# A change to a kernel

A Trainium2 kernel in raw Bass. Each change is traced through the code before it is run; then its result is given, and at the end why.

## The inputs

From the reference program:

~~~python
D_MODEL = 1024
BATCH = 1
SEQ = 1024
DEPTH = 2
HEAD_DIM = 64
BRANCH_WIDTH = D_MODEL
A_Q_HEADS = BRANCH_WIDTH // HEAD_DIM
A_KV_HEADS = 2
A_WINDOW = 128
B_Q_HEADS = BRANCH_WIDTH // HEAD_DIM
B_KV_HEADS = 4
B_PAIRS = ((128, 1), (512, 4), (2048, 16))
N_GROUPS = len(B_PAIRS)
BLOCK = 128
ROT_DIM = HEAD_DIM // 4
ROPE_THETA = 500000.0
EPS = 1e-6
N_MIXERS = 2
N_A = (DEPTH + 1) // 2
N_B = DEPTH // 2
A_COLS = (A_Q_HEADS + 2 * A_KV_HEADS) * HEAD_DIM + BRANCH_WIDTH
B_GROUP_COLS = (B_Q_HEADS + 2 * B_KV_HEADS) * HEAD_DIM
B_COLS = N_GROUPS * B_GROUP_COLS + BRANCH_WIDTH
SCALE = HEAD_DIM ** -0.5
GRID_W = 64
CTX_LEN = 256
N_HEADS = 8
KV_HEADS = 2
GROUP = N_HEADS // KV_HEADS
HEAD_DIM_2 = D_MODEL // N_HEADS
Q_DIM = N_HEADS * HEAD_DIM_2
KV_DIM = KV_HEADS * HEAD_DIM_2
AXIS_DIM = HEAD_DIM_2 // 2
AXIS_PAIRS = AXIS_DIM // 2
ROPE_THETA_2 = 10000.0
Q_BLOCK = 128
ATTN_SCALE = 1.0 / math.sqrt(HEAD_DIM_2)
POOL_WINDOWS = (2, 4, 8, 16)
D_FF = 2816
CONV_W = 3
def setup_inputs(seed=0):
    out = dict(first_inputs(seed))
    for name, value in second_inputs(seed + 1).items():
        if name != "x":
            out[name + "_2"] = value
    return out
def setup_inputs(seed=0):
    import zlib
    import numpy as np
    out = dict(_drawn_inputs(seed))
    spreads = {}
    factors = {'norm_a': 8.0,
     'q_gain_a': 8.0,
     'k_gain_a': 8.0,
     'sinks_a': 8.0,
     'norm_b': 8.0,
     'q_gain_b': 8.0,
     'k_gain_b': 8.0,
     'g_pre_mix_2': 30.28,
     'g_post_ffn_2': 23.6,
     'g_q_2': 64.0,
     'g_k_2': 64.0,
     'b_pool_2': 200.0,
     'pool_scale_2': 200.0,
     'conv_b_2': 200.0,
     'c_2': 2.736,
     'ctx_2': 8.0,
     'c_ctx_2': 8.0,
     'b_mod_2': 8.0,
     'g_post_mix_2': 50.023,
     'g_pre_ffn_2': 8.0,
     'w_qkv_2': 8.0,
     'w_o_2': 8.0,
     'w_pool_2': 8.0,
     'w_up_2': 2.721,
     'conv_w_2': 2.99,
     'w_down_2': 2.721}
    for name, (base, spread) in spreads.items():
        noise = np.random.default_rng([zlib.crc32(name.encode()), seed]).standard_normal(out[name].shape)
        drawn = base * np.exp(spread * noise) if base else spread * noise
        out[name] = __import__('jax').numpy.asarray(drawn.astype(out[name].dtype))
    for name, factor in factors.items():
        out[name] = (out[name] * factor).astype(out[name].dtype)
    return out
~~~

## The kernel

This version passes the check below. Parts that the changes do not touch are left out, as marked.

~~~python
from contextlib import ExitStack
import numpy as np
import concourse.bass as bass
from concourse import mybir
F32 = mybir.dt.float32
F32R = mybir.dt.float32r
ALU = mybir.AluOpType
ACT = mybir.ActivationFunctionType
AX_X = mybir.AxisListType.X
P = 128
D = 1024
KT = D // P
# ... lines 13 to 27 left out
FT = 2816 // P
DFF = 2816
class Count:
    made = []
    def __init__(self, nc, ctx, name):
        self.sem, self.base = ctx.enter_context(nc.semaphore(name)), 0
        Count.made.append(self)
    def at(self, n):
        return self.base + n
    def passed(self, n):
        self.base += n
class Core:
    def __init__(self, nc, ctx):
        self.nc, self.ctx, self.n = nc, ctx, 0
# ... lines 42 to 53 left out
        self.sums = Count(nc, ctx, "sums")
# ... lines 55 to 92 left out
        self.up_used = Count(nc, ctx, "up_used")
        self.down_hi = Count(nc, ctx, "down_hi")
        self.down_lo = Count(nc, ctx, "down_lo")
# ... lines 96 to 125 left out
        self.pooled_act = Count(nc, ctx, "pooled_act")
        self.pooled_dve = Count(nc, ctx, "pooled_dve")
        self.mixed = Count(nc, ctx, "mixed")
        self.mixed_squared = Count(nc, ctx, "mixed_squared")
        self.mixed_mean = Count(nc, ctx, "mixed_mean")
        self.mixed_rstd = Count(nc, ctx, "mixed_rstd")
        self.mixed_scaled = Count(nc, ctx, "mixed_scaled")
        self.x_next = Count(nc, ctx, "x_next")
        self.n_squared = Count(nc, ctx, "n_squared")
        self.n_mean = Count(nc, ctx, "n_mean")
        self.n_rstd = Count(nc, ctx, "n_rstd")
        self.n_rows = Count(nc, ctx, "n_rows")
        self.n_turned = Count(nc, ctx, "n_turned")
        self.n_columns = Count(nc, ctx, "n_columns")
        self.n_high = Count(nc, ctx, "n_high")
        self.n_low = Count(nc, ctx, "n_low")
        self.n_columns_dve = Count(nc, ctx, "n_columns_dve")
        self.combined = Count(nc, ctx, "combined")
        self.combined_high = Count(nc, ctx, "combined_high")
        self.combined_low = Count(nc, ctx, "combined_low")
        self.combined_low_dve = Count(nc, ctx, "combined_low_dve")
        self.weight_sums = Count(nc, ctx, "weight_sums")
        self.products = Count(nc, ctx, "products")
        self.parts_act = Count(nc, ctx, "parts_act")
        self.parts_dve = Count(nc, ctx, "parts_dve")
        self.bias_high = Count(nc, ctx, "bias_high")
        self.bias_rows = Count(nc, ctx, "bias_rows")
        self.pool_ready = Count(nc, ctx, "pool_ready")
        self.row_vectors = Count(nc, ctx, "row_vectors")
        self.post_row = Count(nc, ctx, "post_row")
        self.pre_rows = Count(nc, ctx, "pre_rows")
        self.constants = Count(nc, ctx, "constants")
        self.mod_landed0 = Count(nc, ctx, "mod_landed0")
        self.mod_landed1 = Count(nc, ctx, "mod_landed1")
        self.mod_landed2 = Count(nc, ctx, "mod_landed2")
        self.mod_used = Count(nc, ctx, "mod_used")
        self.mod_sums = Count(nc, ctx, "mod_sums")
        self.mod_turned = Count(nc, ctx, "mod_turned")
        self.mod_reduced = Count(nc, ctx, "mod_reduced")
        self.beside0 = Count(nc, ctx, "beside0")
        self.beside1 = Count(nc, ctx, "beside1")
        self.x_kept = Count(nc, ctx, "x_kept")
        self.early0 = Count(nc, ctx, "early0")
        self.early1 = Count(nc, ctx, "early1")
        self.early2 = Count(nc, ctx, "early2")
        self.early3 = Count(nc, ctx, "early3")
        self.gates0 = Count(nc, ctx, "gates0")
        self.gates1 = Count(nc, ctx, "gates1")
        self.weights_dve = Count(nc, ctx, "weights_dve")
        self.weighed = Count(nc, ctx, "weighed")
        self.earlier_pool = Count(nc, ctx, "earlier_pool")
        self.folded = Count(nc, ctx, "folded")
        self.normed = Count(nc, ctx, "normed")
        self.gated = Count(nc, ctx, "gated")
        self.values_high = Count(nc, ctx, "values_high")
        self.values_low = Count(nc, ctx, "values_low")
        self.first_query = Count(nc, ctx, "first_query")
        self.one_over = Count(nc, ctx, "one_over")
# ... lines 184 to 189 stand in the diff
        for c, base in zip(Count.made, mark):
            c.base = base
    def sb(self, stack, name, shape, dt=F32):
        self.n += 1
# ... lines 194 to 199 stand in the diff
    def __init__(self, core, st, w, chunk0=0, at=None):
        self.core, self.w, self.chunk0, self.cw = core, w, chunk0, w.shape[3]
        if at is None:
            self.raw = core.sb(st, "w_raw", [P, self.HALVES, KT // self.HALVES, self.cw])
            self.hi = core.sb(st, "w_hi", [P, self.RING, self.cw], F32R)
            self.lo = core.sb(st, "w_lo", [P, self.RING, self.cw], F32R)
        else:
            row, place = 4 * self.cw, core.nc.alloc_sbuf_tensor_at
            core.n += 1
            self.raw = place(f"w_raw_{core.n}", [P, self.HALVES, KT // self.HALVES, self.cw], F32, offset=at)
            self.hi = place(f"w_hi_{core.n}", [P, self.RING, self.cw], F32R, offset=at + KT * row)
            self.lo = place(f"w_lo_{core.n}", [P, self.RING, self.cw], F32R, offset=at + (KT + self.RING) * row)
    def load(self, sp, c, h):
        KH = KT // self.HALVES
        sp.dma_start(self.raw[:, h], self.w[self.chunk0 + c, :, h * KH:(h + 1) * KH, :])\
          .then_inc((self.core.raw0, self.core.raw1)[h].sem, 16)
    def split(self, pool, c, k, raws=0, highs=0):
        core, KH = self.core, KT // self.HALVES
        h, s = k // KH, k % self.RING
        if k % KH == 0:
            landed = (core.raw0, core.raw1)[h]
            pool.wait_ge(landed.sem, landed.at(raws + 16 * (c + 1)))
            pool.nop(nofuse=True)
        pool.tensor_copy(self.hi[:, s], self.raw[:, h, k % KH]).then_inc(core.high.sem, 1)
        pool.wait_ge(core.high.sem, core.high.at(highs + c * KT + k + 1))
        pool.nop(nofuse=True)
        pool.tensor_tensor(self.lo[:, s], self.raw[:, h, k % KH], self.hi[:, s].bitcast(F32), ALU.subtract)\
            .then_inc(core.split.sem, 1)
    def first_loads(self, sp):
        for h in range(self.HALVES):
            self.load(sp, 0, h)
    def split_one(self, pool, k):
        core = self.core
        pool.wait_ge(core.raw0.sem, core.raw0.at(16))
        pool.nop(nofuse=True)
        raw, hi, lo = (x.rearrange("p o n -> p (o n)") for x in
                       (self.raw[:, 0, bass.ds(k, 1)], self.hi[:, bass.ds(k, 1)], self.lo[:, bass.ds(k, 1)]))
        pool.tensor_copy(hi, raw).then_inc(core.high.sem, 1)
        pool.wait_ge(core.high.sem, core.high.at(k + 1))
        pool.nop(nofuse=True)
        pool.tensor_tensor(lo, raw, hi.bitcast(F32), ALU.subtract).then_inc(core.split.sem, 1)
    def first_splits(self, pool, done=0):
        for k in range(done, self.RING):
            self.split(pool, 0, k)
def mixer_out(core, T, unsplit, old, weights, X, modulation, context):
    nc, (t_hi, t_lo), ps = core.nc, T, core.ps
    KH, CHUNKS, RING = KT // weights.HALVES, 2, weights.RING
    EARLY = 10
    modulation.SLOTS = 2
    with ExitStack() as st:
        modulation.buffers(st)
        assert nc.sbuf_base <= context.at
        with nc.Block() as block:
            @block.sync
            def _(sp):
                modulation.load(sp, 0)
                context.load_rows(sp)
                modulation.load(sp, 1)
                for k in range(2):
# ... lines 259 to 303 left out
            def _(dve):
                def add(c):
                    cols = slice(512 * c, 512 * c + 512)
# ... lines 307 to 376 left out
    at = (i % 4) * 2 * P + i // 4
# ... lines 378 to 380 left out
        self.core, self.source = core, source
    def buffers(self, st, tiles):
        core = self.core
        self.tiles = tiles
# ... lines 385 to 392 left out
        core = self.core
# ... lines 394 to 398 left out
        core, ss, rs = self.core, self.ss[:, s:s + 1], self.rs[:, s:s + 1]
# ... lines 400 to 410 left out
        core = self.core
# ... lines 412 to 416 left out
        core = self.core
# ... lines 418 to 420 left out
def turn(core, tiles, stage, T=None, scale=None, shift=None, plain=None, ahead=None, kept=None):
# ... lines 422 to 425 left out
        tmp = core.sb(st, "columns", [P, 2, KT, P])
# ... lines 427 to 524 left out
        self.tiles = tiles
# ... lines 526 to 539 left out
class Group:
    def __init__(self, dilation, first, prev, gain, rotary, masks, drams, result=None, earlier=None, gate=None, sink=None, row_factors=None):
# ... lines 542 to 545 left out
        self.dilation, self.first, self.final = dilation, first, result is None
        self.result, self.earlier, self.gate = (None if rows is None else self.by_tiles(rows) for rows in (result, earlier, gate))
# ... lines 548 to 557 left out
    def columns(self, out, u, t):
        features = slice(2 * u, 2 * u + 2) if isinstance(u, int) else bass.ds(2 * u, 2)
# ... lines 560 to 564 left out
        self.core, self.w, self.raw = core, w, raw
# ... lines 566 to 569 left out
        core = self.core
# ... lines 571 to 574 left out
        core = self.core
# ... lines 576 to 581 left out
def mixer(core, T, w, groups, masks, columns, unit_tiles, ahead=None, by_fours=None):
# ... lines 583 to 602 left out
    with ExitStack() as st:
# ... lines 604 to 636 left out
        def pt_bank(half):
            return core.ps[:, 5 + half, :].rearrange("p (h c k) -> p h c k", h=2, c=2)
# ... lines 639 to 651 left out
        def walk(eng, step):
# ... lines 653 to 655 left out
                    def at(stage, t=t, i=i):
                        lag = LAG[stage]
                        if isinstance(i, int) and not 0 <= i - lag < ITEMS:
                            return None
                        group = cur if t >= lag else before
                        if group is None:
                            return None
                        return At(i - lag, (t - lag) % TILES, group, u if t >= lag else u - 1)
# ... lines 664 to 668 left out
            for n, group in enumerate(() if SHARED else groups):
# ... lines 670 to 690 left out
        with nc.Block() as block:
            @block.sync
            def _(sp):
                KH = KT // 2
                def load(u, h):
                    cols = slice(0, UCOLS if not SHARED or u % 2 == 0 else QUAD * HD)
                    sp.dma_start(raw[:, h * KH:(h + 1) * KH, cols], w[u, :, h * KH:(h + 1) * KH, cols]).then_inc((core.raw0, core.raw1)[h].sem, 16)
                def step(sp, at, t, i, u, more):
# ... lines 699 to 702 left out
                    if t in (0, KH) and more:
# ... lines 704 to 707 left out
                        elif has_two_more(u, more):
# ... lines 709 to 744 left out
            def _(pool):
                def split(u, k):
                    cols = slice(0, UCOLS if not SHARED or u % 2 == 0 else QUAD * HD)
# ... lines 748 to 752 left out
                def step(pool, at, t, i, u, more):
                    if more:
                        if t % (KT // 2) == 0:
                            half = (core.raw0, core.raw1)[t // (KT // 2)]
                            pool.wait_ge(half.sem, half.at(u * 16 + 32))
# ... lines 758 to 762 left out
                    elif ahead and isinstance(u, int) and u == NG * UNITS - 1 and 3 <= t < 3 + ahead.RING:
# ... lines 764 to 825 left out
            def _(pe):
# ... lines 827 to 843 left out
                def score(a):
# ... lines 845 to 847 left out
                    for h in range(QUAD):
                        rows = slice(h % 2 * HD, h % 2 * HD + HD)
# ... lines 850 to 852 left out
                def turn(a):
# ... lines 854 to 860 left out
                    elif a.g.final and not (isinstance(a.i, int) and a.i - 5 < FINAL):
# ... lines 862 to 864 left out
                def step(pe, at, t, i, u, more):
# ... lines 866 to 877 left out
                    if a:
                        pe.wait_ge(core.probs.sem, core.probs.at(4 * a.i + 4))
                        for half in range(2):
                            out = (core.probs_t_dve, core.probs_t_act)[half]
                            pe.wait_ge(out.sem, out.at(a.i + 1))
                            for n in range(2):
                                for c in a.slots:
                                    last = nc.tensor.transpose(pt_bank(half)[:, n, c], pr[:, a.par, 2 * half + n, c], core.ident[:])
# ... lines 886 to 1003 left out
            def _(dve):
# ... lines 1005 to 1015 left out
                for n, g in enumerate(groups):
# ... lines 1017 to 1134 left out
    for c, each, more in ((core.split, 1, 0), (core.high, 1, -KT), (core.acc, 1, 0), (core.acc_used_act, 1, 1), (core.sq, 1, 0),
                          (core.sums, 1, 0), (core.rstd, 1, 0), (core.rot_dve, 1, 0), (core.links_pool, 2, 0), (core.rot_pool, 2, 0), (core.scores, 1, 0), (core.least, 4, 4), (core.probs, 4, 0),
                          (core.probs_t, 2, 4), (core.probs_t_dve, 1, 1), (core.probs_t_act, 1, 1), (core.pv, 1, 2),
                          (core.heads_out, 1, 1), (core.kq_out_dve, 1, 0), (core.raw0, 2, 0), (core.raw1, 2, 0)):
# ... lines 1139 to 1166 left out
def latent_attention(core, q, columns, first, rotary, kT_hi, kT_lo, v, v_low, ahead, first_columns, columns_of_first_head):
# ... lines 1168 to 1177 left out
    with ExitStack() as st:
# ... lines 1179 to 1189 left out
        total = core.sb(st, "sums", [P, 4])
# ... lines 1191 to 1193 left out
        with nc.Block() as block:
# ... lines 1195 to 1219 left out
            def _(pe):
# ... lines 1221 to 1229 left out
                def scores(pe, n, t, h, first=False):
# ... lines 1231 to 1233 left out
                    for part, (a, b) in enumerate(PARTS):
# ... lines 1235 to 1246 left out
                def turn_probs(pe, n, h, factors_of):
                    pe.wait_ge(core.probs.sem, core.probs.at(n + 1))
                    for g in range(3):
                        for x, kt in enumerate(GROUPS[g]):
# ... lines 1251 to 1255 left out
                def out(pe, p, j, half):
                    if half == 0:
# ... lines 1258 to 1263 left out
                    for kt in HALF_KEYS[half]:
# ... lines 1265 to 1269 left out
                    if half == 1:
# ... lines 1271 to 1293 left out
                for half in range(2):
                    out(pe, p, QH2 // 2 - 1, half)
# ... lines 1296 to 1298 left out
            def _(pool):
# ... lines 1300 to 1332 left out
                def tile(pool, t, first, more):
                    for h in range(QH2):
# ... lines 1335 to 1343 left out
                        elif not more:
# ... lines 1345 to 1471 left out
class Combined:
    def __init__(self, core, base):
        self.core = core
# ... lines 1475 to 1479 left out
    def moving(self, part, q, k, pairs=slice(0, PAIRS)):
# ... lines 1481 to 1496 left out
class FeedForward:
# ... lines 1498 to 1501 left out
    def __init__(self, core, combined, base, x_at, y, w_up, w_down, conv, hidden_dram, tail):
        self.core, self.combined, self.y, self.w_up, self.w_down = core, combined, y, w_up, w_down
# ... lines 1504 to 1508 left out
        self.sums = place("up_sums", [P, 3, QUARTER], F32, base + SUMS_AT)
# ... lines 1510 to 1516 left out
        self.down_hi = [high[:, 0], high[:, 1], place("down_high_last", [P, D], F32R, base + LAST_AT)[:]]
        self.down_lo = [low[:, 0], low[:, 1], place("down_low_last", [P, D], F32R, base + LAST_AT + RKB)[:]]
        self.h_raw = place("hidden_columns", [P, 2, 512], F32, base + RAW_AT + 6 * RKB)
        high, low = (place(name, [P, 2, 512], F32R, base + LO0_AT + at * RKB) for name, at in (("hidden_high", 0), ("hidden_low", 1)))
        last = place("hidden_last", [P, 2, 512], F32R, base + LAST_AT + 2 * RKB)
        self.h_hi = [high[:, 0], high[:, 1], last[:, 0]]
        self.h_lo = [low[:, 0], low[:, 1], last[:, 1]]
        self.stored = (core.stored0, core.stored1)
        self.downs = (core.raw2, core.raw3)
    def walk(self, eng, step):
        step(eng, 0, 0)
        step(eng, 1, 1)
        with eng.Fori(1, FT // 2 - 1) as i:
            step(eng, 2 * i, 0)
            step(eng, 2 * i + 1, 1)
        step(eng, FT - 2, 0)
        step(eng, FT - 1, 1)
    def final(self, f):
        return isinstance(f, int) and f == FT - 1
# ... lines 1536 to 1543 left out
    def sync(self, sp):
        core, combined, cv, stored, final = self.core, self.combined, self.cv, self.stored, self.final
# ... lines 1546 to 1553 left out
        sp.wait_ge(core.up_lo.sem, core.up_lo.at(3 * FT))
        sp.wait_ge(core.products.sem, core.products.at(7 * (FT - 1)))
# ... lines 1556 to 1558 left out
        sp.wait_ge(core.stored0.sem, core.stored0.at(8 * FT - 16))
        sp.wait_ge(core.stored1.sem, core.stored1.at(8 * FT - 16))
        load(0, 0, 0)
        load(0, 1, 1)
        sp.wait_ge(core.hidden.sem, core.hidden.at(FT))
        sp.dma_start(self.hidden_dram[FT - 1], cv[:, 1]).then_inc(core.stored1.sem, 16)
        def down(h, f, s):
            if h == 0 and isinstance(f, int) and f == FT - 2:
                sp.wait_ge(core.stored0.sem, core.stored0.at(8 * FT))
            if h == 0 and final(f):
                sp.wait_ge(core.stored1.sem, core.stored1.at(8 * FT))
            if h == 1 or not isinstance(f, int) or f > 1:
                sp.wait_ge(core.down_lo.sem, core.down_lo.at(2 * (h * FT + f) - 2))
                load(h, f, s)
        self.walk(sp, lambda sp, f, s: down(0, f, s))
        for f in range(FT):
# ... lines 1575 to 1579 left out
        core = self.core
# ... lines 1581 to 1586 left out
        core = self.core
# ... lines 1588 to 1594 left out
        core = self.core
# ... lines 1596 to 1600 left out
    def gpsimd(self, pool):
        core = self.core
# ... lines 1603 to 1608 left out
        for f in range(FT):
# ... lines 1610 to 1613 left out
        core = self.core
# ... lines 1615 to 1622 left out
        core = self.core
# ... lines 1624 to 1632 left out
        core = self.core
# ... lines 1634 to 1637 left out
    def scalar(self, act):
        core, gate, val, cv, bank, final, high = self.core, self.gate, self.val, self.cv, self.bank, self.final, self.high
        conv, stored, downs = self.conv, self.stored, self.downs
        def split(h, f, s):
            n = h * FT + f
# ... lines 1643 to 1646 left out
            elif to < 2:
                need(act, core.up_used, FT - 1 if isinstance(f, int) and n == FT else n - 1 - h)
            act.activation(self.down_hi[to], self.down_raw[:, s], ACT.Copy).then_inc(core.down_hi.sem, 1)
            act.activation(self.h_hi[to], self.h_raw[:, s], ACT.Copy).then_inc(core.down_hi.sem, 1)
# ... lines 1651 to 1679 left out
        def down(h, f, s):
            if not final(f):
                split(h, f + 1, 1 - s)
            elif h == 0:
                split(1, 0, 0)
        for h in range(2):
            if h == 0:
                self.walk(act, lambda act, f, s: down(0, f, s))
            else:
                for f in range(FT):
# ... lines 1690 to 1697 left out
        core = self.core
# ... lines 1699 to 1703 left out
        core = self.core
# ... lines 1705 to 1717 left out
    def vector(self, dve):
        core, gate, val, cv, bank, final = self.core, self.gate, self.val, self.cv, self.bank, self.final
        conv, TOK = self.conv, TILES * P
        w0, w2 = (lambda f: conv[:, 0, bass.ds(f, 1)]), (lambda f: conv[:, 2, bass.ds(f, 1)])
        def split(h, f, s):
            n = h * FT + f
            to = self.slot(h, f, s)
            dve.wait_ge(core.down_hi.sem, core.down_hi.at(2 * n + 1))
            dve.tensor_tensor(self.down_lo[to], self.down_raw[:, s], self.down_hi[to].bitcast(F32), ALU.subtract).then_inc(core.down_lo.sem, 1)
            dve.wait_ge(core.down_hi.sem, core.down_hi.at(2 * n + 2))
            dve.tensor_tensor(self.h_lo[to], self.h_raw[:, s], self.h_hi[to].bitcast(F32), ALU.subtract).then_inc(core.down_lo.sem, 1)
# ... lines 1729 to 1764 left out
        def down(h, f, s):
            if not final(f):
                split(h, f + 1, 1 - s)
            elif h == 0:
                split(1, 0, 0)
        for h in range(2):
            if h == 0:
                self.walk(dve, lambda dve, f, s: down(0, f, s))
            else:
                for f in range(FT):
                    down(1, f, f % 2)
                    core.enter(self.tail.mark)
                    self.tail.vector_early(dve, f)
                    core.enter(self.mark)
            for b in range(1, 0 if h and self.tail.TAKES_SUMS else 8, 2):
                dve.wait_ge(core.acc.sem, core.acc.at(8 * h + b + 1))
                dve.tensor_copy(self.y[:, 4 * h + b // 2, 512:D], core.ps[:, b, :]).then_inc(core.acc_used_dve.sem, 1)
    def product(self, n, s, first, last):
        nc, (w, z, b, start, _) = self.core.nc, self.ORDER[n]
        out, again = self.bank(s, b)[:, first * P:last * P], {} if start and first == 0 else {"skip_group_check": True}
        for k in range(4):
            a_hi, a_lo = self.hi[s][:, w, k], self.lo[s][:, w, k]
            z_hi, z_lo = (self.combined.moving(part, z, k, slice(first, last)) for part in range(2))
            nc.tensor.matmul(out, a_hi, z_hi, start=(start and k == 0 and first == 0), stop=False, **again)
            nc.tensor.matmul(out, a_hi, z_lo, start=False, stop=False, **again)
            done = nc.tensor.matmul(out, a_lo, z_hi, start=False, stop=(k == 3), **again)
        return done
    def first_half(self, pe, n):
        core = self.core
        core.enter(self.mark)
        pe.wait_ge(core.up_lo.sem, core.up_lo.at(self.ORDER[n][4]))
        self.product(n, 0, 0, PAIRS // 2)
    def tensor(self, pe):
        core, nc, final = self.core, self.core.nc, self.final
        h_hi, h_lo, down_hi, down_lo = self.h_hi, self.h_lo, self.down_hi, self.down_lo
        def first_step(pe):
            for n in self.FIRST_ORDER:
                if n == 0:
                    pe.wait_ge(core.n_low.sem, core.n_low.at(-1))
                elif n == 1:
                    pe.wait_ge(core.combined_low_dve.sem, core.combined_low_dve.at(0))
                elif n == 2:
                    pe.wait_ge(core.combined_low.sem, core.combined_low.at(0))
                elif n == 3:
                    pe.wait_ge(core.parts_act.sem, core.parts_act.at(1))
                elif n == 4:
                    pe.wait_ge(core.parts_dve.sem, core.parts_dve.at(1))
                elif n == 5:
                    pe.wait_ge(core.n_low.sem, core.n_low.at(0))
                    pe.wait_ge(core.parts_act.sem, core.parts_act.at(2))
                pe.wait_ge(core.up_lo.sem, core.up_lo.at(self.ORDER[n][4]))
                self.product(n, 0, PAIRS // 2 if n in self.HALVED else 0, PAIRS).then_inc(core.products.sem, 1)
        def step(pe, f, s):
            if isinstance(f, int) and f == 0:
                return first_step(pe)
            for n, (w, z, b, start, part) in enumerate(self.ORDER):
                pe.wait_ge(core.up_lo.sem, core.up_lo.at(3 * f + part))
                if n == 0:
                    need(pe, core.parts_act, 3 * f - 3)
                elif start:
                    need(pe, core.parts_dve, 5 * f - 10 + (2, 3, 5)[b - 1])
                elif b == 1:
                    pe.wait_ge(core.parts_dve.sem, core.parts_dve.at(5 * f + 1))
                else:
                    pe.wait_ge(core.parts_act.sem, core.parts_act.at(3 * f + (1, 0, 2)[b]))
                self.product(n, s, 0, PAIRS).then_inc(core.products.sem, 1)
        self.walk(pe, step)
        for h in range(2):
            def down(pe, f, s):
                begin, end = isinstance(f, int) and f == 0, final(f)
# ... lines 1835 to 1840 stand in the diff
                        pe.wait_ge(core.parts_dve.sem, core.parts_dve.at(5 * (FT - 1 + b // 4)))
                    if begin and h == 1:
                        used = (core.acc_used_act, core.acc_used_dve)[b % 2]
                        pe.wait_ge(used.sem, used.at(b // 2 + 1))
                    out, t, cols = core.ps[:, b, :], slice((b // 2) * P, (b // 2) * P + P), slice((b % 2) * 512, (b % 2) * 512 + 512)
                    for to in (0, 2) if h == 1 and end else (s,):
                        nc.tensor.matmul(out, h_hi[to][:, t], down_hi[to][:, cols], start=begin, stop=False)
                        nc.tensor.matmul(out, h_hi[to][:, t], down_lo[to][:, cols], start=False, stop=False)
                        last = nc.tensor.matmul(out, h_lo[to][:, t], down_hi[to][:, cols], start=False, stop=(end and to == self.slot(h, f, s)))
                    if end:
                        last.then_inc(core.acc.sem, 1)
                if not end:
                    last.then_inc(core.up_used.sem, 1)
            self.walk(pe, down)
    def passed(self):
        core = self.core
        for c, n in ((core.raw0, 16 * FT), (core.up_hi, 3 * FT), (core.up_lo, 3 * FT), (core.weight_sums, 4 * FT), (core.products, 7 * FT),
# ... lines 1858 to 1863 stand in the diff
    def __init__(self, core, base, w):
        self.core, self.w = core, w
        core.n += 1
        at = core.nc.alloc_sbuf_tensor_at
        self.raw = at(f"out_raw_{core.n}", [P, 2, KT // 2, 512], F32, offset=base)
        K = RKB // 4
        self.first = at(f"out_split_first_{core.n}", [P, 2, 4, 512], F32R, offset=base + 168 * K)
        self.rest_high = at(f"out_high_rest_{core.n}", [P, 4, 512], F32R, offset=base + 140 * K)
        self.rest_low = at(f"out_low_rest_{core.n}", [P, 3, 512], F32R, offset=base + 148 * K)
        self.last_low = at(f"out_low_last_{core.n}", [P, 512], F32R, offset=base + 184 * K)
    def high(self, k):
        return self.first[:, 0, k] if k < 4 else self.rest_high[:, k - 4]
    def low(self, k):
        return self.first[:, 1, k] if k < 4 else self.rest_low[:, k - 4] if k < KT - 1 else self.last_low[:]
    def load(self, sp, c, h):
        sp.dma_start(self.raw[:, h], self.w[c, :, 4 * h:4 * h + 4, :]).then_inc((self.core.raw0, self.core.raw1)[h].sem, 16)
    def split(self, pool, c, k):
        core, n = self.core, c * KT + k
        if k % 4 == 0:
            landed = (core.raw0, core.raw1)[k // 4]
            pool.wait_ge(landed.sem, landed.at(16 * c + 16))
            pool.nop(nofuse=True)
        pool.tensor_copy(self.high(k), self.raw[:, k // 4, k % 4]).then_inc(core.high.sem, 1)
        pool.wait_ge(core.high.sem, core.high.at(n + 1))
        pool.nop(nofuse=True)
        pool.tensor_tensor(self.low(k), self.raw[:, k // 4, k % 4], self.high(k).bitcast(F32), ALU.subtract).then_inc(core.split.sem, 1)
    def first_loads(self, sp):
        for h in range(2):
            self.load(sp, 0, h)
class OutProjection:
    SLOTS = TILES + 2
    SPLIT_EARLY = KT // 2
    def __init__(self, core, base, X, kept, factor_row, scale, shift, weights, ahead):
        self.core, self.X, self.kept, self.weights, self.combined = core, X, kept, weights, ahead.combined
        self.factor_row, self.scale, self.shift, self.ahead = factor_row, scale, shift, ahead
        at, K = core.nc.alloc_sbuf_tensor_at, RKB // 4
        self.first_columns = at("out_first_columns", [P, TILES, 2, P], F32R, offset=base + 154 * K)
        self.T = at("out_columns", [P, TILES, 2, KT, P], F32R, offset=base + 48 * K)
        self.tmp = [at(f"out_normed_columns{j}", [P, 2, 2, QUARTER], F32, offset=base + K * a) for j, a in enumerate((34, 76, 90, 140))]
        self.old = [at(f"out_old_rows{m}", [P, D], F32, offset=base + K * a) for m, a in enumerate((28, 42, 48, 52, 56, 60, 64, 84))]
        self.nrows = at("out_normed_rows", [P, 2, D], F32, offset=base + RAW_AT)
        self.factor = at("out_factor", [P, D], F32, offset=base + SUMS_AT)
        stats = core.stats[:, 0:6 * TILES].rearrange("p (n m) -> p n m", m=TILES)
        self.ss, self.rs = stats[:, 0:3], stats[:, 3:5]
    def tile_at(self, i, lag):
        m = i - lag
        return m if 0 <= m < TILES else None
    def own(self, j):
        t = self.tmp[j]
        return t[:, 0, 0], t[:, 0, 1], t[:, 1, 0], t[:, 1, 1]
    def whole(self, j):
        return self.tmp[j][:].rearrange("p m h n -> p (m h n)")
    def landed(self, eng, m):
        ready = (self.core.ready0, self.core.ready1)[m % 2]
        eng.wait_ge(ready.sem, ready.at(16 * (m // 2) + 16))
    def projected(self, eng, m):
        eng.wait_ge(self.core.acc.sem, self.core.acc.at(TILES + m + 1))
    def turn_bank(self, m):
        return 6 if m == TILES - 1 else 2 if m % 2 else 4
    def first_weights_split(self, eng):
        core = self.core
# ... lines 1925 to 1928 left out
        core, weights = self.core, self.weights
# ... lines 1930 to 1952 left out
        core, rs, weights = self.core, self.rs, self.weights
# ... lines 1954 to 1971 left out
    def scalar(self, act):
        core, X, T, ps = self.core, self.X, self.T, self.core.ps
        columns = X[:].rearrange("p m (k t) -> p k m t", t=P)
# ... lines 1975 to 2006 left out
        def high(m):
# ... lines 2008 to 2012 left out
            elif m >= 4:
# ... lines 2014 to 2055 left out
        for part in range(2):
            combined_high(3, part)
    def vector(self, dve):
        core, X, T, rs, ps = self.core, self.X, self.T, self.rs, self.core.ps
        columns = X[:].rearrange("p m (k t) -> p k m t", t=P)
        for n, k in enumerate((*range(1, KT), 0)):
# ... lines 2062 to 2123 left out
        for part in range(2):
# ... lines 2125 to 2129 left out
        for part in range(2):
            combined(3, part)
        combined_low(2, 1)
        for part in range(2):
            combined_low(3, part)
    def tensor(self, pe):
        core, nc, ps, T, weights = self.core, self.core.nc, self.core.ps, self.T, self.weights
# ... lines 2137 to 2198 left out
        core, n = self.core, TILES
# ... lines 2200 to 2208 left out
class Final:
    TAKES_SUMS = True
    def __init__(self, core, base, X, kept, factor_row, out):
        self.core, self.X, self.kept, self.factor_row, self.out = core, X, kept, factor_row, out
        at = core.nc.alloc_sbuf_tensor_at
# ... lines 2214 to 2217 left out
    def sync_early(self, sp, f):
        core = self.core
# ... lines 2220 to 2224 left out
        if f >= FT - EARLY:
            self.store(sp, f - (FT - EARLY))
    def store(self, sp, m):
        core = self.core
        sp.wait_ge(core.x_new.sem, core.x_new.at(m + 1))
        sp.dma_start(self.out[0, m * P:(m + 1) * P, :], self.X[:, m]).then_inc(core.loads.sem, 16)
    def sync(self, sp):
        core = self.core
# ... lines 2233 to 2235 left out
        for half in range(2):
            cols = slice(512 * half, 512 * half + 512)
            sp.wait_ge(core.x_new.sem, core.x_new.at(TILES + half))
# ... lines 2239 to 2244 left out
        core = self.core
# ... lines 2246 to 2265 left out
        core, rs = self.core, self.rs
# ... lines 2267 to 2276 left out
        core, y = self.core, self.X[:, m]
# ... lines 2278 to 2287 left out
    def vector(self, dve):
        core, X = self.core, self.X
        dve.wait_ge(core.ready1.sem, core.ready1.at(16 * (TILES - EARLY)))
        for m in range(EARLY, TILES):
# ... lines 2292 to 2295 left out
            for cols in (slice(0, D),) if m < TILES - 1 else (slice(0, 512), slice(512, D)):
# ... lines 2297 to 2301 left out
        core, n = self.core, TILES
# ... lines 2303 to 2305 left out
def opening(core, I, T, X, vec, vcol, nsink, c_row, row_factors, modulation, gate_rows, unit, columns_at):
    nc, (t_hi, t_lo) = core.nc, T
    KH, CHUNKS = KT // 2, 2
    arrived = (core.raw2, core.raw3, core.early0, core.early1, core.early2, core.early3, core.gates0, core.gates1)
    with ExitStack() as st:
        core.sb(st, "w_first_units", [P, 3, KT, UCOLS])
        columns = nc.alloc_sbuf_tensor_at("x_columns", [P, KT, TILES * P], F32, offset=columns_at)
# ... lines 2313 to 2318 left out
        modulation.sums = core.sb(st, "mod_sums", [P, 2, modulation.blocks])
# ... lines 2320 to 2322 left out
        sums = core.sb(st, "row_sums", [P, TILES])
        gain = vcol("norm_a")
        with nc.Block() as block:
# ... lines 2326 to 2361 left out
            def _(pool):
# ... lines 2363 to 2391 left out
                for k in range(KT):
                    if k % KH == 0:
                        half = (core.raw0, core.raw1)[k // KH]
                        pool.wait_ge(half.sem, half.at(32))
# ... lines 2396 to 2465 left out
class Modulation:
    SLOTS = 3
    def __init__(self, core, w, first, blocks, rows, outs, bias, both=0):
        self.core, self.w, self.first, self.blocks, self.both = core, w, first, blocks, both
# ... lines 2470 to 2474 left out
        self.sums = self.core.sb(st, "mod_sums", [P, len(self.rows), self.blocks])
# ... lines 2476 to 2478 left out
        core = self.core
        if q >= self.SLOTS:
            sp.wait_ge(core.mod_sums.sem, core.mod_sums.at(self.before(2 * (q - self.SLOTS + 1))))
        at = self.first + 2 * q
        sp.dma_start(self.raw[:, q % self.SLOTS], self.w[at:at + 2].rearrange("b p n -> p b n")).then_inc(self.landed[q % self.SLOTS].sem, 16)
    def products(self, dve, a, b):
        core = self.core
# ... lines 2486 to 2496 left out
    def shift(self, dve):
        core = self.core
        dve.wait_ge(core.mod_sums.sem, core.mod_sums.at(self.before(self.blocks)))
        for v, out in enumerate(self.outs):
            n = self.both if v else self.blocks
            cols = slice(self.first, self.first + n)
            dve.tensor_tensor(out[:, cols], self.sums[:, v, 0:n], self.bias[:, cols], ALU.add)
    def passed(self):
        for s, c in enumerate(self.landed[:self.SLOTS]):
            c.passed(16 * len(range(s, self.pairs, self.SLOTS)))
        self.core.mod_sums.passed(self.before(self.blocks))
def out_and_gate(core, T, unsplit, old, kept, weights, w_gate, norm_row, X, modulation, gate_rows, w_unit, units):
    nc, (t_hi, t_lo), ps = core.nc, T, core.ps
    KH, EARLY = KT // 2, 16
    with ExitStack() as st:
# ... lines 2512 to 2525 left out
        def raw_landed(pool, n):
            h = (n % KT) // KH
            half = (core.raw0, core.raw1)[h]
            pool.wait_ge(half.sem, half.at(16 * (n // KT) + 16))
# ... lines 2530 to 2542 left out
        with nc.Block() as block:
# ... lines 2544 to 2589 left out
            def _(pool):
                def split(n):
# ... lines 2592 to 2594 left out
                    elif KH <= n < KT or KT + KH < n < 2 * KT:
                        pool.wait_ge(core.split_used.sem, core.split_used.at(n - KH + 1 if n < KT else n - KT + 1))
                    elif n >= 2 * KT + KH:
# ... lines 2598 to 2645 left out
            def _(dve):
                def add(c, m):
                    cols = slice(512 * c, 512 * c + 512)
# ... lines 2649 to 2675 left out
            def _(pe):
# ... lines 2677 to 2695 left out
                for k in range(KT):
# ... lines 2697 to 2702 left out
                    for m in range(TILES):
# ... lines 2704 to 2706 left out
                        elif m == TILES - 1:
# ... lines 2708 to 2758 left out
        place, at = core.nc.alloc_sbuf_tensor_at, CONTEXT_AT
        self.core, self.rows_dram, self.w, self.gain, self.scales, self.shifts, self.pre = core, rows, w, gain, scales, shifts, pre
# ... lines 2761 to 2766 left out
        self.at = at - 12 * D
# ... lines 2768 to 2771 left out
        core = self.core
# ... lines 2773 to 2780 left out
        core = self.core
# ... lines 2782 to 2785 left out
        core = self.core
# ... lines 2787 to 2791 left out
        core = self.core
# ... lines 2793 to 2799 left out
        core = self.core
# ... lines 2801 to 2806 left out
        core = self.core
# ... lines 2808 to 2810 left out
        core = self.core
# ... lines 2812 to 2818 left out
        core = self.core
# ... lines 2820 to 2825 left out
        core = self.core
# ... lines 2827 to 2831 left out
        core, made = self.core, (self.core.n_columns, self.core.n_columns_dve)[t]
# ... lines 2833 to 2835 left out
        core = self.core
# ... lines 2837 to 2840 left out
        core, n = self.core, CTX_TILES
# ... lines 2842 to 2847 left out
        self.core, self.X, self.tables, self.gain_dram = core, X, tables, gain
# ... lines 2849 to 2851 left out
        self.sums = core.sb(st, "query_sums", [P, QH2])
# ... lines 2853 to 2860 left out
        core = self.core
# ... lines 2862 to 2865 left out
        done = self.core.first_query
# ... lines 2867 to 2869 left out
        core, done = self.core, self.core.first_query
# ... lines 2871 to 2877 left out
        core, done = self.core, self.core.first_query
# ... lines 2879 to 2897 left out
        core = self.core
# ... lines 2899 to 2901 left out
class Latents:
    HIGHS = {0: range(0, 6), 1: range(6, 8), 2: range(8, 16)}
    LOWS = {0: range(0, 3), 1: range(3, 8)}
    def __init__(self, core, st, front, X, kept, w, gain_k, tables, tables_dram, kT, v, rows, lines, context, first):
        self.core, self.X, self.kept, self.w, self.gain_k_dram = core, X, kept, w, gain_k
# ... lines 2907 to 2912 left out
        self.raw = [at(f"query_weights_raw{n}", [P, 2, 512], F32, offset=place) for n, place in
                    enumerate((front, front + RKB, first.rows_at, first.rows_at + RKB))]
# ... lines 2915 to 2931 left out
    def halves(self, t):
# ... lines 2933 to 2952 left out
    def gpsimd(self, pool):
# ... lines 2954 to 2963 left out
        for t in range(ALL_TILES):
# ... lines 2965 to 2975 left out
            if t >= CTX_TILES:
                n = t - CTX_TILES
                a, b, c, sn = self.halves(t)
# ... lines 2979 to 3051 left out
    def vector(self, dve):
# ... lines 3053 to 3075 left out
        def keys_low(t):
            cols = slice(t * P, (t + 1) * P)
# ... lines 3078 to 3080 left out
        for t in range(ALL_TILES):
# ... lines 3082 to 3105 left out
            if t >= CTX_TILES:
                m = t - CTX_TILES
                a, b, c, sn = self.halves(t)
# ... lines 3109 to 3218 left out
class PoolMix:
    TAKES_SUMS = True
    def __init__(self, core, base, x_at, X, kept, rows, I, scale, shift, ahead):
# ... lines 3222 to 3224 left out
        def at(name, shape, dt, offset):
            return core.nc.alloc_sbuf_tensor_at(f"{name}_{core.n}", shape, dt, offset=base + int(offset * RKB))
# ... lines 3227 to 3233 left out
        split = [(at(f"pool_rows_high{m}", [P, D], F32R, a), at(f"pool_rows_low{m}", [P, D], F32R, b)) for m, (a, b) in enumerate(places)]
# ... lines 3235 to 3246 left out
        self.beside = [at("rows_beside_even", [P, D // 2], F32R, 46.125), at("rows_beside_odd", [P, D // 2], F32R, 38)]
# ... lines 3248 to 3271 left out
    def sync_early(self, sp, f):
# ... lines 3273 to 3293 left out
        if f == FT - 2:
# ... lines 3295 to 3300 left out
    def load_beside(self, sp, p):
# ... lines 3302 to 3310 left out
        for rows in before + after + ends:
            n = 16 if at >= 16 and ends else 8
            for half in range(2):
                to = slice(64 * half + at, 64 * half + at + n)
                sp.dma_start(self.beside[p % 2][to].bitcast(F32), rows[:, 512 * half:512 * half + 512].bitcast(F32)).then_inc(landed.sem, 16)
# ... lines 3316 to 3321 left out
    def sync(self, sp):
# ... lines 3323 to 3325 left out
        sp.wait_ge(core.down_lo.sem, core.down_lo.at(0))
# ... lines 3327 to 3402 left out
    def scalar_early(self, act, f):
# ... lines 3404 to 3427 left out
        if f == FT - 1:
            act.wait_ge(core.means_low.sem, core.means_low.at(2))
            act.wait_ge(core.bias_rows.sem, core.bias_rows.at(1))
    def scalar(self, act):
        core, X, ps = self.core, self.X, self.core.ps
        def square_sums(m):
            n = m - EARLY
            for half, ss, done in ((0, self.ss_y, core.sq), (1, self.ss_half, core.y_squared)):
                act.wait_ge(core.acc.sem, core.acc.at(2 * n + half + 1 - 8))
                self.square(act, ps[:, 2 * n + half, :], self.junk[:, 0:512], ss[:, m:m + 1], done, (n, m)[half] + 1)
# ... lines 3438 to 3531 left out
    def vector_early(self, dve, f):
        core = self.core
        if f == 0:
            halves = self.bias[:].rearrange("p (k n) -> p k n", n=P)
            dve.wait_ge(core.products.sem, core.products.at(0))
            dve.tensor_scalar(halves, core.ones[0:P // 2].unsqueeze(1).broadcast_to([P // 2, KT, P]), 0.0, None, ALU.mult).then_inc(core.pool_ready.sem, 1)
# ... lines 3538 to 3548 left out
        if f == 14:
            last = slice(P // 2, P // 2 + 1)
# ... lines 3551 to 3591 left out
    def vector(self, dve):
        core, X, ps = self.core, self.X, self.core.ps
        def weigh_sums(m):
            n = m - EARLY
            for half, done in ((0, core.sq), (1, core.y_squared)):
                cols = slice(512 * half, 512 * half + 512)
                dve.wait_ge(done.sem, done.at((n, m)[half] + 1))
                dve.tensor_tensor(X[:, m, cols], ps[:, 2 * n + half, :], self.f_post[:, cols], ALU.mult).then_inc(core.y_scaled.sem, 1)
# ... lines 3600 to 3698 left out
    def tensor(self, pe):
        core, nc, ps, H, L, B = self.core, self.core.nc, self.core.ps, self.H, self.L, self.B
        def pool_pair(p, half):
# ... lines 3702 to 3710 left out
            for b in range(4 * half, 4 * half + 4):
                g, cols = b // 2, slice(b * P, (b + 1) * P)
                out = ps[:, b // 2, (b % 2) * 2 * P:(b % 2 + 1) * 2 * P]
                own, next_to = B[:, g, 1:3], B[:, g, 0:2]
                rows = slice(64 * (b // 4), 64 * (b // 4) + self.beside_rows(p))
# ... lines 3716 to 3718 left out
                nc.tensor.matmul(ends, self.beside[p % 2][rows, (b % 4) * P:(b % 4 + 1) * P], self.E[rows, kind, g], start=False, stop=False)
# ... lines 3720 to 3722 left out
        def mix(m):
# ... lines 3724 to 3730 left out
            for half in range(2):
                bank = ps[:, 4 + half]
                nc.tensor.matmul(bank, self.one[:], self.bias[:, half * 512:half * 512 + 512], start=True, stop=False)
                for g in (2 * half, 2 * half + 1):
# ... lines 3735 to 3785 left out
def in_one_block(core, phases):
# ... lines 3787 to 3789 left out
    end = core.mark()
# ... lines 3791 to 3816 left out
    core.enter(end)
VECTORS = {}
_at = 0
for _name, _n in (("norm_a", 8), ("norm_b", 8), ("g_pre_mix", 16), ("g_post_mix", 16), ("g_pre_ffn", 16), ("g_post_ffn", 16),
                  ("b_mod", 96), ("conv0", 4 * FT), ("conv1", 4 * FT)):
# ... lines 3822 to 3826 left out
def build(nc, I, out, stop=None):
    with ExitStack() as ctx:
# ... lines 3829 to 3851 left out
        hidden_dram = nc.dram_tensor("hidden_columns", (FT, P, TILES * P), F32, kind="Internal").ap()
# ... lines 3853 to 3928 left out
        def feed_forward(i, tail):
            conv = vec[:, VECTORS[f"conv{i}"]:VECTORS[f"conv{i}"] + 4 * FT].rearrange("p (a f) -> p a f", a=4)
# ... lines 3931 to 3976 left out
def constants():
# ... lines 3978 to 3994 left out
    for g, w in enumerate((2, 4, 8, 16)):
# ... lines 3996 to 3998 left out
    one, two = slice(P, 2 * P), slice(2 * P, 3 * P)
# ... lines 4000 to 4004 left out
    for half in (0, P // 2):
        for kind, parts in enumerate((((after, 1),) * 2 + ((first, 0),) * 3, ((before, 0),) * 2 + ((after, 1),) * 2, ((before, 0),) * 2 + ((last, 1),) * 3)):
            at = half
# ... lines 4008 to 4013 left out
def laid_out(a):
# ... lines 4015 to 4019 left out
    w_up = a["w_up_2"].reshape(2, KT, P, 2, FT, P).transpose(0, 4, 2, 3, 1, 5).reshape(2, FT, P, 4, QUARTER)
    arrays = {
# ... lines 4022 to 4029 left out
        "w_up": w_up, "w_down": a["w_down_2"].reshape(2, FT, P, D),
# ... lines 4031 to 4048 left out
~~~

## The check

Each version is built for the chip and then run in the instruction-level simulator with its race detector on. The run must end, and the outputs must be finite and agree with the reference within bounds. A version can fail by a data race, a semaphore race, a deadlock, NaN or inf, wrong values, a read of memory that it has not written, or a refusal by the build. The simulator fills memory that was never written with NaN and refuses most reads of bytes that still belong to an earlier tile.

## Change 1, to the kernel above

~~~diff
--- before.py
+++ after.py
@@ -184,6 +184,7 @@
         self.unit_raw = Count(nc, ctx, "unit_raw")
         self.unit_high = Count(nc, ctx, "unit_high")
         self.gate_stored = Count(nc, ctx, "gate_stored")
+        self.halves = Count(nc, ctx, "halves")
     def mark(self):
         return [c.base for c in Count.made]
     def enter(self, mark):
@@ -194,6 +195,11 @@
         return stack.enter_context(self.nc.sbuf_tensor(f"{name}_{self.n}", shape, dt))
 def bcast(ap, n):
     return ap.unsqueeze(2).broadcast_to([ap.shape[0], ap.shape[1], n])
+def beside(nc, lower, upper):
+    for n, (x, w) in enumerate(((0, 0), (0, 1), (1, 0))):
+        for half, (out, first, xs, ws) in ((slice(0, P // 2), lower), (slice(P // 2, P), upper)):
+            last = nc.tensor.matmul(out, xs[x][half], ws[w][half], start=(first and n == 0), stop=False, skip_group_check=True)
+    return last
 class Weights:
     RING = 4
     HALVES = 2
@@ -1835,6 +1841,22 @@
                 if h == 1 and isinstance(f, int) and f == FT - 2:
                     return
                 pe.wait_ge(core.down_lo.sem, core.down_lo.at(2 * (h * FT + f) + 2))
+                def part(b):
+                    t, cols = slice((b // 2) * P, (b // 2) * P + P), slice((b % 2) * 512, (b % 2) * 512 + 512)
+                    return core.ps[:, b, :], False, (h_hi[s][:, t], h_lo[s][:, t]), (down_hi[s][:, cols], down_lo[s][:, cols])
+                if not begin and not end:
+                    crossed = 7 * (h * (FT - 2) + f - 1)
+                    for b in range(8):
+                        if b >= 4:
+                            pe.wait_ge(core.halves.sem, core.halves.at(crossed + b - 3))
+                        elif not isinstance(f, int) or f > 1:
+                            if b < 3:
+                                pe.wait_ge(core.halves.sem, core.halves.at(crossed + b - 2))
+                            else:
+                                pe.wait_ge(core.up_used.sem, core.up_used.at(h * (FT - 1) + f))
+                        done = core.halves if b < 7 else core.up_used
+                        beside(nc, part(b), part((b + 4) % 8)).then_inc(done.sem, 1)
+                    return
                 for b in range(8):
                     if begin and h == 0 and b % 4 == 0:
                         pe.wait_ge(core.parts_act.sem, core.parts_act.at(3 * (FT - 1 + b // 4)))
@@ -1858,6 +1880,7 @@
                      (core.parts_act, 3 * FT), (core.parts_dve, 5 * FT), (core.gate_mid, FT), (core.gate_used, 2 * FT), (core.expo, FT),
                      (core.hidden, FT), (core.stored0, 8 * FT), (core.stored1, 8 * FT), (core.raw2, 32 * FT), (core.raw3, 32 * FT),
                      (core.down_hi, 4 * FT), (core.down_lo, 4 * FT), (core.up_used, 2 * (FT - 1) - 1), (core.acc, 16),
+                     (core.halves, 7 * (2 * FT - 5)),
                      (core.acc_used_act, 4 if self.tail.TAKES_SUMS else 8), (core.acc_used_dve, 4 if self.tail.TAKES_SUMS else 8)):
             c.passed(n)
 class OutWeights:
~~~

### Trace

1. Hunks, in order.
 - `Core.__init__` gains `self.halves = Count(nc, ctx, "halves")`, one more semaphore, last in `Count.made`.
 - A module function `beside(nc, lower, upper)` issues six matmuls. They alternate between partitions 0-63 and 64-127 of the operands and write two PSUM outputs.
 - In `FeedForward.tensor`, `down` gets a branch for every f that is neither first nor last. It uses all eight PSUM banks, slots `s` of `h_hi`, `h_lo`, `down_hi`, `down_lo`, and the semaphores `halves` and `up_used`.
 - `passed` advances `halves` by `7 * (2 * FT - 5)`.

2. The new names. `beside` is a module function, while `self.beside` in `PoolMix` is an attribute, so the two do not meet. `Latents.halves` is a method of another class. `Count.made` gains its entry inside `Core.__init__`, before any `core.mark()` is taken by phases built on that core, so the zip in `enter` covers it. The printed counters number under the 256 semaphores on the core, of which some are reserved, although some lines of `Core` are left out.

3. Unpacking in `beside`. `part(b)` returns `(out, False, (h_hi, h_lo), (down_hi, down_lo))`, which matches `(out, first, xs, ws)`. The pairs (0,0), (0,1), (1,0) give hi·hi, hi·lo and lo·hi, the three products of the full-height path. `xs[x][half]` is [64, 128], `ws[w][half]` is [64, 512], and the output is [128, 512] fp32, one bank. Both operands start at the same partition, 0 or 64, a legal row position. F32R operands over 64 rows already occur in the passing `matmul(ends, self.beside[p % 2][rows, ...], self.E[rows, kind, g], ...)`.

4. Is every bank given both halves of K once per f? Step b puts the lower half in bank b and the upper half in bank (b + 4) % 8, with `part((b + 4) % 8)` choosing t and cols for that bank. Bank 0 gets lower at b = 0 and upper at b = 4; bank 5 gets upper at b = 1 and lower at b = 5. Every bank gets six half products, equal to three full ones. `start=False` throughout accumulates on what f = 0 wrote with `start=begin`. That write set the bits of all 512 columns in all four quadrants, and no later start occurs in the group. The values hold.

5. Row tiles and banks. The Trainium skill's page on PSUM says that different row tiles may not access one bank at the same time and that software must order them. Inside one step the two tiles go to banks b and b + 4, which differ. Steps 0 to 3 together touch each bank once. Step 4 is the first to bring the other tile to a bank: lower to bank 4, which had upper at step 0, and upper to bank 0, which had lower at step 0. The wait is `core.halves.at(crossed + b - 3)` = crossed + 1, the increment of step 0. For b = 7 it is crossed + 4, the increment of step 3. The increment sits on the last matmul of the step, the upper one. Does it also cover the lower matmul before it? The TensorE page says concurrent matmuls complete in exact program order and that one increment on the last tile is sound. That closes it.

6. From one f to the next, h = 0. At f = 1, crossed = 7 * (0 + 0) = 0, and steps 0 to 6 bring `halves` to 7; step 7 increments `up_used` instead. At f = 2, crossed = 7. Step 0 writes lower to bank 0, which had upper at step 4 of f = 1, and upper to bank 4, which had lower at that same step. Step 4 of f = 1 left `halves` at 5, and the wait is 7 + 0 - 2 = 5. Step 2 waits for 7, left by step 6. Step 3 needs step 7, which is counted on `up_used`: f = 0 makes it 1, f = 1 makes it 2, and the wait is `at(0 + 2)` = 2. In the middle, f = 10: crossed = 63, step 1 waits for 62, and step 5 of f = 9 left 56 + 6 = 62. This closes.

7. h = 1. The middle trips of h = 0 are f = 1 to 20, twenty of them, so `halves` stands at 140. At h = 1, f = 1, crossed = 7 * (20 + 0) = 140. `up_used` after h = 0 is 21, because f = 21 takes the `if not end` exit without it; h = 1, f = 0 makes it 22 and f = 1 makes it 23. At f = 2, b = 3 waits for `at(21 + 2)` = 23. The return at `f == FT - 2` precedes the new code, so the middle trips are 1 to 19. The last middle trip, f = 19, uses crossed = 7 * 38 = 266 and ends at 273.

8. Totals. 20 + 19 = 39 middle trips and 7 * 39 = 273; `7 * (2 * 22 - 5)` = 273. `up_used` still rises once per non-final step, 21 + 20 = 41 = `2 * (FT - 1) - 1`. The second layer's base is therefore right. No wait names a value whose increment comes later in the PE queue, so PE does not wait on itself for ever.

9. The loop. In the `Fori` trips f is an expression, `isinstance(f, int)` is False, so `begin` and `end` are False and the branch is taken with the waits on. `7 * (... + f - 1) + b - 3` is affine in f, like the existing `2 * (h * FT + f) + 2`. Trips 0, 1, 20 and 21 are ints. Only f = 1 skips the b < 4 waits.

10. Is the skip at f = 1 safe, and the change back to whole tiles at f = 21? At f = 0 each bank is written by a 128-row matmul, then f = 1 writes with 64-row tiles. Bank 7, written last at f = 0, is next reached by upper at step 3, eighteen matmuls later. At the end, a full matmul to bank 0 follows step 4's upper by eighteen half matmuls, and the one to bank 3 follows step 7's upper by nine full matmuls. A full matmul occupies both row groups, and the page states that matmuls start and complete in program order. The measured collision is for row tiles of one tiling mode. The skill does not treat a whole tile against a half tile separately, so this leaves a small doubt.

11. Release of the SBUF slots. ACT's split waits `need(act, core.up_used, ...)` before it rewrites slots below 2, except at h = 1, f = 1, where it waits for `core.acc.at(8)`. `up_used` now rides on step 7's last matmul, which completes after all 48 matmuls of the trip, so every read of slot s is done. The `down_lo.at(2 * (h * FT + f) + 2)` wait before the branch still covers all four operands: each low write follows its high one through `down_hi`.

12. Group close and readers. The branch has `stop=False` with `skip_group_check=True`; f = 21 still gives `stop=True` and increments `acc`, and in-order completion puts all earlier half matmuls before it. ACT and DVE read banks only after `acc`, so no engine touches these banks beside PE.

13. Weighing. No fault was found. The riskiest new access is the upper tile's write to bank 0 at step 4 after the lower one at step 0, closed by `pe.wait_ge(core.halves.sem, core.halves.at(crossed + b - 3))`. The remaining doubt is the unwaited change between whole and half row tiles at f = 1 and f = 21, which would show as a PSUM conflict. A pass is forecast.

Verdict before the run: it passes the check (chance of passing: 83 in 100).

### Result

The version passed the check. It also gave the right result on a Trainium2 chip.

## Why change 1 passed

A near version failed with a data race:

~~~text
PsumBankConflict: PSUM bank conflict (core 0): PE WRITE(ps) and the earlier PE WRITE(ps) both use PSUM bank 4, partitions 0-31, and nothing orders them: the earlier instruction is PE instruction #12563 and engine PE is only synchronized with PE instructions through #12533. PSUM collision: two Tensor Engine matmuls from different row tiles (stationary operands at SBUF partitions 64 and 0, tiling mode 64x128) write the same PSUM bank quadrant (partitions 0-127 and 0-127) without ordering. The PE array runs different row tiles of one tiling mode concurrently; on trn2 this is NRT error 1004 (PSUM_COLLISION) at 4 or more fp32 columns per matmul and silently wrong sums at 1-2 columns.
[cut]
~~~

From that version to this one:

~~~diff
--- before.py
+++ after.py
@@ -185,4 +185,5 @@
         self.unit_high = Count(nc, ctx, "unit_high")
         self.gate_stored = Count(nc, ctx, "gate_stored")
+        self.halves = Count(nc, ctx, "halves")
     def mark(self):
         return [c.base for c in Count.made]
@@ -1845,7 +1846,15 @@
                     return core.ps[:, b, :], False, (h_hi[s][:, t], h_lo[s][:, t]), (down_hi[s][:, cols], down_lo[s][:, cols])
                 if not begin and not end:
+                    crossed = 7 * (h * (FT - 2) + f - 1)
                     for b in range(8):
-                        last = beside(nc, part(b), part((b + 4) % 8))
-                    last.then_inc(core.up_used.sem, 1)
+                        if b >= 4:
+                            pe.wait_ge(core.halves.sem, core.halves.at(crossed + b - 3))
+                        elif not isinstance(f, int) or f > 1:
+                            if b < 3:
+                                pe.wait_ge(core.halves.sem, core.halves.at(crossed + b - 2))
+                            else:
+                                pe.wait_ge(core.up_used.sem, core.up_used.at(h * (FT - 1) + f))
+                        done = core.halves if b < 7 else core.up_used
+                        beside(nc, part(b), part((b + 4) % 8)).then_inc(done.sem, 1)
                     return
                 for b in range(8):
@@ -1872,4 +1881,5 @@
                      (core.hidden, FT), (core.stored0, 8 * FT), (core.stored1, 8 * FT), (core.raw2, 32 * FT), (core.raw3, 32 * FT),
                      (core.down_hi, 4 * FT), (core.down_lo, 4 * FT), (core.up_used, 2 * (FT - 1) - 1), (core.acc, 16),
+                     (core.halves, 7 * (2 * FT - 5)),
                      (core.acc_used_act, 4 if self.tail.TAKES_SUMS else 8), (core.acc_used_dve, 4 if self.tail.TAKES_SUMS else 8)):
             c.passed(n)
~~~

The weak place is a bank that passes from one 64-row tile to the other. `beside` sends the lower half to bank b and the upper half to bank (b + 4) % 8, so bank 4 gets the upper tile at b = 0 and the lower tile at b = 4. The rule comes from the message and the Trainium skill's PSUM page: different row tiles may not write one bank at the same time, and software must order them.

The near version issued the eight steps with one increment, after the loop, on `up_used`. Its message names bank 4, row tiles at partitions 64 and 0, and PE synchronized only through an earlier instruction. The pair is likely b = 0 and b = 4 of one trip.

Here `pe.wait_ge(core.halves.sem, core.halves.at(crossed + b - 3))` holds b = 4 until step 0's increment. For b below 3 of the next trip, `at(crossed + b - 2)` waits for steps 4 to 6. Step 3 waits for step 7 through `core.up_used.at(h * (FT - 1) + f)`. The increment is on the upper matmul, the last issued; the TensorE page has matmuls completing in program order, so it covers the lower one too.

The count closes: 20 + 19 trips of seven give 273, which `7 * (2 * FT - 5)` passes on.

The trace in hindsight. The forecast was right. Steps 5 and 6 decided it: the in-trip wait on `halves`, and the waits that carry the crossing into the next f.

Step 10 is false in "upper at step 3, eighteen matmuls later": 18 matmuls (steps 0 to 2) stand before step 3, whose first upper matmul is the second issued, so 19 come between. The eighteen half matmuls between step 4's upper and the full matmul to bank 0 are those of steps 5 to 7, and that part holds. The bank 3 count, nine full matmuls for banks 0 to 2, holds at h = 0 alone: at h = 1 the last trip takes `for to in (0, 2)`, six matmuls to a bank, so eighteen stand before bank 3. Step 3's "F32R operands over 64 rows already occur" is not shown: that slice runs for `self.beside_rows(p)` rows from 0 or 64, and the number is not printed.

The result settles the unwaited change between whole and half tiles at f = 1 and f = 21: checker and chip both accepted it.

To carry over. When full-height matmuls are split into two row tiles running beside each other, list for each PSUM bank quadrant every handover from one tile to the other, within a trip and into the next, and find a completion wait or an explicit drain for each.
